# A change to a kernel

A Trainium2 kernel in raw Bass. Each change is traced through the code before it is run; then its result is given, and at the end why.

## The inputs

From the reference program:

~~~python
D_MODEL = 1024
BATCH = 1
SEQ = 512
DEPTH = 1
DEC_BATCH = 8
DEC_SEQ = 4
PAST_LEN = 1024
PAGE_SIZE = 128
GLA_HEADS = 4
GLA_DK = 64
GLA_DV = 128
GLA_GATE_RANK = 16
GLA_TAU = 16.0
GLA_CHUNK = 16
GLA_WIDTH = GLA_HEADS * GLA_DV
NSA_HEADS = 8
NSA_KV_GROUPS = 2
NSA_REP = NSA_HEADS // NSA_KV_GROUPS
NSA_DH = 64
NSA_WIDTH = NSA_HEADS * NSA_DH
KV_WIDTH = NSA_KV_GROUPS * NSA_DH
CMP_STRIDE = 16
CMP_LEN = 2 * CMP_STRIDE
SEL_BLOCK = 64
SEL_PER = SEL_BLOCK // CMP_STRIDE
SEL_TOP_N = 16
WINDOW = 512
Q_BLOCK = 64
D_FF = 2816
CONV_W = 3
RMS_EPS = 1e-6
BIG = 1e30
IN_SIZES = (GLA_HEADS * GLA_DK, GLA_HEADS * GLA_DK, GLA_WIDTH, GLA_GATE_RANK, GLA_WIDTH,
            NSA_WIDTH, KV_WIDTH, KV_WIDTH, KV_WIDTH, KV_WIDTH, KV_WIDTH, KV_WIDTH, 3 * NSA_HEADS)
D_IN = sum(IN_SIZES)
kernel_name = "hymba_gla_nsa_convffn_step"
~~~

The reference program's inputs, by name, type and shape:

~~~text
x_prompt: float32 [1, 512, 1024]
x_sample: float32 [8, 4, 1024]
cache_kv: float32 [1, 80, 128, 4, 2, 64]
cache_win: float32 [1, 8, 512, 2, 2, 64]
state_gla: float32 [1, 8, 4, 64, 128]
state_conv: float32 [1, 8, 2, 2816]
page_table: int32 [8, 8]
c_prompt: float32 [1, 1024]
c_sample: float32 [8, 1024]
norm1: float32 [1, 1024]
norm2: float32 [1, 1024]
w_ada: float32 [1, 1024, 6144]
b_ada: float32 [1, 6144]
w_in: float32 [1, 1024, 2856]
w_gla_a: float32 [1, 16, 256]
b_gla_a: float32 [1, 256]
gla_norm: float32 [1, 512]
q_norm: float32 [1, 64]
kc_norm: float32 [1, 64]
ks_norm: float32 [1, 64]
kw_norm: float32 [1, 64]
w_ck: float32 [1, 32, 64, 64]
w_cv: float32 [1, 32, 64, 64]
nsa_norm: float32 [1, 512]
w_out: float32 [1, 1024, 1024]
w_up: float32 [1, 1024, 2816]
w_gate: float32 [1, 1024, 2816]
conv_w: float32 [1, 3, 2816]
conv_b: float32 [1, 2816]
w_down: float32 [1, 2816, 1024]
~~~

## The kernel

This version passes the check below. Parts that the changes do not touch are left out, as marked.

~~~python
import math
from contextlib import ExitStack
import numpy as np
import concourse.bass as bass
from concourse import mybir
F32 = mybir.dt.float32
I32 = mybir.dt.int32
F32R = mybir.dt.float32r
ALU = mybir.AluOpType
ACT = mybir.ActivationFunctionType
AX = mybir.AxisListType
P = 128
D = 1024
KD = D // P
SEQ = 512
NB = 8
TS = 4
# ... lines 18 to 21 left out
TOK = SEQ + NS
# ... lines 23 to 25 left out
ROWS = [P] * QT + [NS]
# ... lines 27 to 33 left out
G = 2
R = 4
# ... lines 36 to 46 left out
SEQS = 1 + NB
# ... lines 48 to 50 left out
C_GQ, C_GV, C_GA, C_GR, C_NQ, C_KC, C_END = 0, 512, 1024, 1040, 1552, 2064, 2856
Z_GV, Z_Q, Z_KC, Z_VC, Z_KS, Z_VS, Z_KW, Z_VW, Z_NG = 0, 512, 1024, 1152, 1280, 1408, 1536, 1664, 1792
ZW = Z_NG + 3 * G * R
PTW = 1664
STREAM = ([("a", n) for n in range(4)]
          + [("w", C_GA, 528), ("w", 0, 512), ("w", C_GV, 512),
# ... lines 57 to 62 stand in the diff
    for n, item in enumerate(STREAM):
        if item[0] == "a":
            continue
        c0, width = item[1], item[2]
        if c0 == 0:
            units += [("f", n, ("gqk", j), P * j, P) for j in range(4)]
        elif c0 == C_GA:
            units += [("f", n, ("gr", j), 16 + P * j, P) for j in range(4)] + [("g", n, ("ga", 0), 0, 16)]
        else:
            z = 0 if c0 == C_GV else Z_Q + c0 - C_NQ
            units += [("t", n, (z, t), 0, width) for t in range(TILES)]
    return units
LATE = 176
UNITS = projection_units()
EARLY = 14
def constant_columns():
    at, cols = 0, {}
    for name, width in (("ident", P), ("eps", 1), ("fold", BAND), ("tri", P), ("tri16", P), ("stri", NS), ("stri16", NS),
# ... lines 81 to 83 left out
        cols[name] = (at, at + width)
        at += width
    return cols, at
# ... lines 87 to 129 left out
class Steps:
    def __init__(self, eng, sem):
        self.eng, self.sem, self.base, self.n, self.i, self.per = eng, sem, 0, 0, None, 0
    def mark(self, ins):
        ins.then_inc(self.sem, 1)
        self.n += 1
    def settle(self):
        at = self.base + self.n
        self.eng.wait_ge(self.sem, at if self.i is None else self.i * self.per + at)
    def link(self, ins):
        self.mark(ins)
        self.settle()
# ... lines 142 to 146 left out
def hybrid_layer(nc, A, out, cst):
    scr_gate = nc.dram_tensor("scr_gate", (SPT, G * R, TS, 3, TURNS), F32, kind="Internal").ap()
    with ExitStack() as ctx:
        def sb(name, shape, dt=F32):
            return ctx.enter_context(nc.sbuf_tensor(name, shape, dt))
        def sem(name):
            return ctx.enter_context(nc.semaphore(name))
        ctx.enter_context(nc.allow_non_contiguous_dma(reason="small gathers of gates and scalars"))
        twin = [ctx.enter_context(nc.psum_tensor(f"bank{n}", [P, 2, 512], F32)) for n in ("01", "23", "47", "56")]
        bank = [twin[n][:, h, :] for n, h in ((0, 0), (0, 1), (1, 0), (1, 1), (2, 0), (3, 0), (3, 1), (2, 1))]
# ... lines 157 to 167 left out
        with ExitStack() as scope:
            feat, ring, z, gr, qk, room, cs = [scope.enter_context(nc.sbuf_tensor(n, sh, F32)) for n, sh in shapes.items()]
# ... lines 170 to 175 left out
        mod = sb("mod", [P, 6 * KD, SEQS])
        gain = sb("gain", [P, KD, SEQS])
        cols = sb("cols", [P, 74])
# ... lines 179 to 199 left out
        def spread(ap, n):
            return ap.unsqueeze(len(ap.shape)).to_broadcast(list(ap.shape) + [n])
# ... lines 202 to 209 left out
        cond, cexp = at(0, P, rows=SEQS * KD), at(1024, P, rows=SEQS * KD)
# ... lines 211 to 290 left out
        feat_f, qk_f = feat[:, :, :].rearrange("p a b -> p (a b)"), qk[:, :, :].rearrange("p a b -> p (a b)")
# ... lines 292 to 297 left out
                return u_low[0][c], u_high[0][c]
            return u_low[1][0][:, 0:b - a], u_high[1][0][:, 0:b - a]
        def down_tile(s, k):
            c = k // KD
# ... lines 302 to 309 stand in the diff
        ada_out, ada_row, ada_t, mod_ok = map(sem, ("ada_out", "ada_row", "ada_t", "mod_ok"))
        rstd_ok, xn_ok, xn_t, feat_ok, fe_ok, ld_x0 = map(sem, ("rstd_ok", "xn_ok", "xn_t", "feat_ok", "fe_ok", "ld_x0"))
        unit_out, unit_act, unit_dve, samp_out, samp_ok, sr_out, sr_ok = map(
            sem, ("unit_out", "unit_act", "unit_dve", "samp_out", "samp_ok", "sr_out", "sr_ok"))
        qsq_ok, qss_ok, qrs_ok, qn_ok, q_t, qT_ok, k_t, kT_ok, kv_ok = map(
            sem, ("qsq_ok", "qss_ok", "qrs_ok", "qn_ok", "q_t", "qT_ok", "k_t", "kT_ok", "kv_ok"))
        gexp_ok, gate_ok = map(sem, ("gexp_ok", "gate_ok"))
        la_out, la_ok, lal_ok, lag_ok, b_out, dl_ok, ex_ok, glaq_ok = map(
            sem, ("la_out", "la_ok", "lal_ok", "lag_ok", "b_out", "dl_ok", "ex_ok", "glaq_ok"))
        dec_ok, keyc_ok, att_out, att_ok, o_out, o_ok = map(
            sem, ("dec_ok", "keyc_ok", "att_out", "att_ok", "o_out", "o_ok"))
        ld_s0, vm_ok, sg_out, sg_ok = map(sem, ("ld_s0", "vm_ok", "sg_out", "sg_ok"))
        gla_over, ld_wk, ld_wv = map(sem, ("gla_over", "ld_wk", "ld_wv"))
        st, st_y = sem("st"), sem("st_y")
        st_gla, st_gate = sem("st_gla"), sem("st_gate")
        cmp_pe, cmp_dve, cmp_act = map(sem, ("cmp_pe", "cmp_dve", "cmp_act"))
        cs_out, cs_ok, ce_ok, cp_ok, cpt_out, cpt_ok = map(
            sem, ("cs_out", "cs_ok", "ce_ok", "cp_ok", "cpt_out", "cpt_ok"))
        hb_free, hb_ok, s_out, s_ok, e_ok, f_ok, t_out, ta_ok, td_ok = map(
            sem, ("hb_free", "hb_ok", "s_out", "s_ok", "e_ok", "f_ok", "t_out", "ta_ok", "td_ok"))
        pv_out, op_out, osq_ok, ov_ok, ss_out, orr_ok, mg_t = map(
            sem, ("pv_out", "op_out", "osq_ok", "ov_ok", "ss_out", "orr_ok", "mg_t"))
        ld_k = [[sem(f"ld_k{n}{h}") for h in range(2)] for n in range(2)]
        ld_v, v_free, dt_out, dt_act, dt_dve, dq_ok = map(sem, ("ld_v", "v_free", "dt_out", "dt_act", "dt_dve", "dq_ok"))
        da_pe, da_dve, da_act = map(sem, ("da_pe", "da_dve", "da_act"))
        ld_g, mx_act, mx_t, mx_ok = map(sem, ("ld_g", "mx_act", "mx_t", "mx_ok"))
        mgs_ok, mxq_ok = map(sem, ("mgs_ok", "mxq_ok"))
        gs_ok, init_ok = sem("gs_ok"), sem("init_ok")
        ld_w = [sem(f"ld_w{k}") for k in range(2)]
        ld_u = [[sem(f"ld_u{k}{j}") for j in range(2)] for k in range(2)]
        ld_d = [[sem(f"ld_d{k}{c}") for c in range(3)] for k in range(2)]
        w_high_ok, w_split, u_high_ok, u_split, d_high_ok, d_split = map(
            sem, ("w_high_ok", "w_split", "u_high_ok", "u_split", "d_high_ok", "d_split"))
        fh_ok, fl_ok, ah_ok, al_ok = map(sem, ("fh_ok", "fl_ok", "ah_ok", "al_ok"))
        y_ok, res_ok, a_ok = [[sem(f"{n}_ok{k}") for k in range(2)] for n in ("y", "res", "a")]
        y_out, yt_out = map(sem, ("y_out", "yt_out"))
        u_out, cv_ok, cvd_ok, gel_ok = map(sem, ("u_out", "cv_ok", "cvd_ok", "gel_ok"))
        ut_t, ut_ok = sem("ut_t"), sem("ut_ok")
        dve_steps, act_steps = sem("dve_steps"), sem("act_steps")
        ATT = [(r, br, t, g) for r in range(R) for br in range(2) for t in range(QT) for g in range(G)]
# ... lines 350 to 359 left out
        for n, item in enumerate(STREAM):
            mine = [u for u in UNITS if u[1] == n]
            done_a, done_u = done_a + (item[0] == "a"), done_u + len(mine)
            DONE.append((ada_out, done_a) if not mine else (sr_out, 4) if item[1] == 0 else (sr_out, 2) if item[1] == C_GA
                        else (unit_out, done_u - (mine[0][0] == "t")))
        ROWED = [STREAM.index(w) for w in (("w", 0, 512), ("w", C_GA, 528), ("w", C_GV, 512), ("w", C_NQ, 512), ("w", C_KC, 512),
# ... lines 366 to 373 left out
        def w_in_high(n, k):
# ... lines 375 to 377 left out
                return z[:, k, 1024:1536] if k < 5 else cs[:, EC + 2048 + (k - 5) * 512:EC + 2048 + (k - 4) * 512]
            if n == SPLIT[2]:
                return ring[:, 0, k * 512:(k + 1) * 512]
            return at(14000, KD, STREAM[n][2])[:, k, :]
        def w_in_raw(n, k):
# ... lines 383 to 389 stand in the diff
            return bank[(4 if m < 4 else 2 if m < 10 else 5) + m % 2]
        def ada_rows(m):
            if m >= 10:
                return zf[:, 6400 + (m - 10) * 512:6400 + (m - 9) * 512]
            return arow[(0 if m < 4 else 2 if m < 8 else 4) + m % 2]
        def stream_slot(n):
            p = PLACE[n]
            if p == 4:
                return at(14000, KD * 512)
            if p == 5:
                return at(6144, KD * 512)
            if p == 6:
                return zf[:, 2304:2304 + KD * 512]
            return ring[:, p, :] if p < 2 else zf[:, (p - 2) * SLOT:(p - 1) * SLOT]
        def loaded(n):
            if PLACE[n] >= 4:
                return ld_frows, 64 + 16 * (PLACE[n] - 4)
            return ld_place[PLACE[n]], 16 * PLACE[:n + 1].count(PLACE[n])
        KC2_DONE = DONE[ROWED[5]]
        def unit_bank(n):
            return bank[n % 4] if n < EARLY else bank[n % 2]
        def unit_home(unit):
            kind, _, (name, j), _, width = unit
            if kind == "t":
                return z[0:ROWS[j], j, name:name + width]
            return {"gqk": gqk[:, j, 0:SEQ], "ga": gaT[:, 0:SEQ], "gr": gr[:, j, 0:SEQ]}[name]
        PIECES = 7 * SPT
        def piece_home(p):
# ... lines 418 to 420 left out
            half = slice(w // 3 * 512, (w // 3 + 1) * 512)
            blocks = slice(w // 3 * 32, (w // 3 + 1) * 32)
            return dTs[:, s, half] if w % 3 == 2 else dTc[w % 3][:, :, s, blocks]
# ... lines 424 to 435 left out
            return bank[X_BANK[k]][:, 0:SEQ] if k < KD else bank[X_BANK[k]][:, P:P + KD * NS]
        def behind(eng, s, n):
            if n > 0:
                eng.wait_ge(s, n)
# ... lines 440 to 447 stand in the diff
                             A[name].rearrange("l (k p) -> (l k) p", p=P)).then_inc(ld_rows, 16)
            for name, row in (("kc_norm", 64), ("q_norm", 65)):
                for g in range(G):
                    sp.dma_start(rows[row:row + 1, g * DH:(g + 1) * DH], A[name]).then_inc(ld_rows, 16)
            nsa_rows = A["nsa_norm"].rearrange("l (g r d) -> (l r) g d", g=G, r=R)
            for g in range(G):
                sp.dma_start(rows[70:74, g * DH:(g + 1) * DH], nsa_rows[:, g, :]).then_inc(ld_rows, 16)
            w_ada = A["w_ada"].rearrange("l (k p) n -> (l p) k n", p=P)
            w_in = A["w_in"].rearrange("l (k p) n -> (l p) k n", p=P)
            def load_block_weights():
                for kv, name, ld in ((1, "w_cv", ld_wv), (0, "w_ck", ld_wk)):
                    halves = A[name][0].rearrange("(h j) d e -> h d j e", h=2)
# ... lines 460 to 462 left out
            for n, item in enumerate(STREAM):
                former = [m for m in range(n) if PLACE[m] == PLACE[n]]
                if former and PLACE[n] < 5:
                    sp.wait_ge(*DONE[former[-1]])
                if PLACE[n] == 4:
                    sp.wait_ge(xn_ok, TILES)
                if item == ("a", 7):
                    sp.wait_ge(unit_out, 23)
                if item == ("a", 9):
                    sp.wait_ge(*KC2_DONE)
                    load_block_weights()
                if item == ("a", 10):
# ... lines 475 to 483 stand in the diff
                    sp.dma_start(frows[0:16, :],
                                 A["state_conv"].rearrange("l b k f -> (l b k) f")).then_inc(ld_frows, 16)
                    sp.dma_start(frows[16:19, :], A["conv_w"][0]).then_inc(ld_frows, 16)
                    sp.dma_start(frows[19:20, :], A["conv_b"]).then_inc(ld_frows, 16)
                    sp.dma_start(wga[:, :], A["w_gla_a"][0]).then_inc(ld_small, 16)
                    sp.dma_start(bga[:, :], A["b_gla_a"]).then_inc(ld_small, 16)
                    for j, name in enumerate(("ks_norm", "kw_norm")):
                        sp.dma_start(kgain[:, j, :], A[name][0].partition_broadcast(P)).then_inc(ld_small, 16)
                    sp.dma_start(table[:, :],
                                 A["page_table"].rearrange("b n -> (b n)").unsqueeze(0)).then_inc(ld_small, 16)
                    sp.dma_start(cs[:, FIRST:EC], cst[:, FIRST:EC]).then_inc(ld_consts, 16)
            sp.wait_ge(ld_small, 80)
            cache = A["cache_kv"].rearrange("l n p a g d -> (l n) p (a g d)")
            window = A["cache_win"].rearrange("l b (t p) a g d -> (l b) p t (a g d)", p=P)
            def page_numbers(b):
                return [sp.value_load(table[0:1, b * PAGES + n:b * PAGES + n + 1],
                                      min_val=0, max_val=A["cache_kv"].shape[1] - 1) for n in range(PAGES)]
# ... lines 501 to 522 left out
            sp.dma_start(xt, A["x_prompt"].rearrange("b (t p) d -> (b p) t d", p=P)).then_inc(ld_x, 16)
            sp.dma_start(xst, A["x_sample"].rearrange("b t d -> (b t) d")).then_inc(ld_x, 16)
            sp.wait_ge(da_pe, 10 * (TURNS - 1) + 2)
            for n in range(KD):
                s = n % 2
                if n == 4:
                    sp.wait_ge(y_out, 1)
                    for m in (10, 11):
                        at_ = STREAM.index(("a", m))
                        sp.dma_start(stream_slot(at_).rearrange("p (k n) -> p k n", k=KD),
                                     w_ada[:, :, m * 512:(m + 1) * 512]).then_inc(ld_frows, 16)
# ... lines 534 to 549 left out
            w_down = A["w_down"][0].rearrange("(k p) n -> p k n", p=P)
            y_p, y_s = out[0].rearrange("b (t p) d -> (b p) t d", p=P), out[1].rearrange("b t d -> (b t) d")
            def load_down(n):
                for c, (k0, k1) in enumerate(PARTS):
# ... lines 554 to 559 left out
                    sp.dma_start(down_part(n % 2, c)[0].rearrange("p (k n) -> p k n", n=P),
                                 w_down[:, k0:k1, n * P:(n + 1) * P]).then_inc(ld_d[n % 2][c], 16)
            def store_result(n):
                sp.wait_ge(res_ok[n % 2], 2 * (n // 2) + 2)
                col = slice(n * P, (n + 1) * P)
# ... lines 565 to 572 left out
                if n + 2 < KD:
                    load_down(n + 2)
                store_result(n)
            sp.wait_ge(st, 16 * 12)
            sp.wait_ge(st_y, 16 * (2 + 2 * KD))
# ... lines 578 to 584 stand in the diff
        def _(pool):
            kv_p, kv_s, win_p, win_s = out[2], out[3], out[4], out[5]
            pool.dma_start(x[:, 0:QT, :], A["x_prompt"].rearrange("b (t p) d -> (b p) t d", p=P)).then_inc(ld_x0, 16)
            pool.dma_start(x[0:NS, QT, :], A["x_sample"].rearrange("b t d -> (b t) d")).then_inc(ld_x0, 16)
            pool.wait_ge(feat_ok, 6)
            pool.dma_start(win_s[0, :, 0:WIN - TS].rearrange("b k a g d -> b (k a g d)"),
                           A["cache_win"][0, :, TS:WIN].rearrange("b k a g d -> b (k a g d)")).then_inc(st, 16)
# ... lines 592 to 598 left out
            pool.wait_ge(ld_consts, 16)
# ... lines 600 to 615 left out
            pool.wait_ge(ld_consts, 32)
# ... lines 617 to 621 left out
            for b in range(NB):
                pool.dma_start(scr_gate[b % SPT, :, :, :, b // SPT].rearrange("h t j -> t j h"),
                               gates[b * TS:(b + 1) * TS, QT, :].rearrange("t (j h) -> t j h", j=3)).then_inc(st_gate, 16)
# ... lines 625 to 630 left out
            for b in range(NB):
                pool.dma_start(win_s[0, b, WIN - TS:WIN].rearrange("t a g d -> t (a g d)"),
                               z[b * TS:(b + 1) * TS, QT, Z_KW:Z_NG]).then_inc(st, 16)
# ... lines 634 to 660 left out
            def square_sum(n):
                pool.wait_ge(mx_act, TILES + 4 + n)
                pool.tensor_tensor(hacc, hsq[0] if n == 1 else hacc, hsq[n % 2], ALU.add).then_inc(vm_ok, 1)
# ... lines 664 to 680 left out
            src, dst = per_seq(hT[:, :, SEQ:TOK]), per_seq(feat[:, :, SEQ:TOK])
            pool.tensor_tensor(dst, src, spread(gain[:, :, 1:SEQS], TS), ALU.mult).then_inc(vm_ok, 1)
            pool.wait_ge(mx_act, TILES + 4 + KD)
            pool.wait_ge(vm_ok, NB + KD - 1)
            pool.tensor_tensor(feat[:, :, SEQ:TOK], feat[:, :, SEQ:TOK], among(hrs[:, SEQ:TOK], KD), ALU.mult).then_inc(vm_ok, 1)
            pool.wait_ge(vm_ok, NB + KD)
            pool.tensor_tensor(dst, dst, spread(mod[:, 3 * KD:4 * KD, 1:SEQS], TS), ALU.add).then_inc(vm_ok, 1)
# ... lines 688 to 695 left out
        def _(pe):
            def flip(dst, src, n=P):
                return pe.transpose(dst, src, ident[0:n, 0:n])
            pe.wait_ge(ld_const, 16)
            pe.wait_ge(ld_rows, 16 * 10)
            flip(bank[0][:, 0:74], rows, 74).then_inc(cols_t, 1)
            pe.wait_ge(csil_ok, 1)
# ... lines 703 to 712 stand in the diff
            def norm_transposes(turn):
                pe.wait_ge(xn_ok, TILES * (turn + 1))
                norm_columns(turn, 0, 5)
                for k in range(KD):
                    last = flip(bank[6][:, k * NS:(k + 1) * NS], xn[0:NS, QT, k * P:(k + 1) * P], NS)
                last.then_inc(xn_t, 1)
            def ada_group(m):
                n = STREAM.index(("a", m))
                pe.wait_ge(*loaded(n))
                w = stream_slot(n)[:, 0:KD * 512].rearrange("p (k n) -> p k n", k=KD)
                if m == 4:
                    pe.wait_ge(unit_act, EARLY // 2)
                    pe.wait_ge(unit_dve, EARLY // 2)
                if m >= 2:
                    pe.wait_ge(mod_ok, m - 1)
                for k in range(KD):
                    band = slice((k % 4) * BAND, (k % 4 + 1) * BAND)
                    last = pe.matmul(ada_bank(m)[band, :], cT[:, k, :], w[:, k, :],
                                     start=(k < 4), stop=(k >= 4), skip_group_check=True)
                last.then_inc(ada_out, 1)
            def ada_flip(m):
                pe.wait_ge(ada_row, m + 1)
                for e in range(4):
                    last = pe.matmul(ada_bank(m)[:, e * SEQS:(e + 1) * SEQS], ada_rows(m)[:, e * P:(e + 1) * P],
                                     const("fold")[:, 0:SEQS], start=True, stop=True)
                last.then_inc(ada_t, 1)
            def unit_product(u):
                kind, n, dst, c0, width = UNITS[u]
                pe.wait_ge(*loaded(n))
                item = STREAM[n]
                w = stream_slot(n)[:, 0:KD * item[2]].rearrange("p (k n) -> p k n", k=KD)
                if u >= 4:
                    pe.wait_ge(unit_act if u % 2 == 0 else unit_dve, (u - 4) // 2 + 1 if u < EARLY else u // 2)
                b = unit_bank(u)
                if kind == "t" and dst[1] == QT:
                    r = ROWED.index(n)
                    pe.wait_ge(sr_ok, ROW_NTH[r])
                    last = pe.matmul(b[0:NS, 0:width], const("fold"), row_home(r)[:, 0:width], start=True, stop=True)
                elif kind == "g":
                    pe.wait_ge(sr_ok, BAND_NTH)
                    last = pe.matmul(b[0:width, :], const("fold")[:, 0:width], garow, start=True, stop=True)
                elif kind == "t":
                    i, rows_ = SPLIT.index(n), slice(dst[1] * P, (dst[1] + 1) * P)
                    out_ = b[:, 0:width]
                    def low_weights(stop):
                        pe.wait_ge(u_split, i + 1)
                        for k in range(KD):
                            ins = pe.matmul(out_, rounded(qk[:, k, rows_]), rounded(w_in_raw(n, k)),
                                            start=False, stop=(stop and k == KD - 1))
                        return ins
                    def low_features(stop):
                        for k in range(KD):
                            pe.wait_ge(fl_ok, k + 1)
                            ins = pe.matmul(out_, rounded(feat[:, k, rows_]), rounded(w_in_high(n, k)),
                                            start=False, stop=(stop and k == KD - 1))
                        return ins
                    for k in range(KD):
                        pe.wait_ge(fh_ok, k + 1)
                        pe.wait_ge(u_high_ok, KD // 2 * i + k // 2 + 1)
                        pe.matmul(out_, rounded(qk[:, k, rows_]), rounded(w_in_high(n, k)), start=(k == 0), stop=False)
                    if i == 0:
                        low_weights(False)
                        last = low_features(True)
                    else:
                        low_features(False)
                        last = low_weights(True)
                else:
                    for k in range(KD):
# ... lines 781 to 786 stand in the diff
                pe.wait_ge(*loaded(n))
                w = stream_slot(n)[:, 0:KD * item[2]].rearrange("p (k n) -> p k n", k=KD)
                c0 = 16 if item[1] == C_GA else 0
                if c0:
                    for k in range(KD):
                        pe.matmul(bank[6][0:16, 0:NS], w[:, k, 0:16], feat[:, k, SEQ:TOK], start=(k == 0), stop=(k == KD - 1))
                for k in range(KD):
                    band = slice((k % 4) * BAND, (k % 4 + 1) * BAND)
                    last = pe.matmul(bank[ROW_BANK[r]][band, 0:item[2] - c0], feat[:, k, SEQ:TOK], w[:, k, c0:item[2]],
                                     start=(k < 4), stop=(k >= 4), skip_group_check=True)
                last.then_inc(sr_out, 1)
            def gate_rows():
                n = ROWED[1]
                w = stream_slot(n)[:, 0:KD * 528].rearrange("p (k n) -> p k n", k=KD)
                for k in range(KD):
                    band = slice((k % 4) * BAND, (k % 4 + 1) * BAND)
                    last = pe.matmul(bank[4][band, :], w[:, k, 0:BAND], feat[:, k, 0:SEQ],
                                     start=(k < 4), stop=(k >= 4), skip_group_check=True)
                last.then_inc(sr_out, 1)
            def sample_columns(r):
                pe.wait_ge(sr_ok, ROW_NTH[r])
                for j in range(4):
                    dst = bank[7][:, j * NS:(j + 1) * NS] if r == 0 else bank[6][:, (j + 1) * NS:(j + 2) * NS]
                    last = pe.matmul(dst, row_home(r)[:, j * P:(j + 1) * P], const("fold"), start=True, stop=True)
                last.then_inc(samp_out, 1)
            pe.wait_ge(cT_ok, 1)
            ada_group(0)
# ... lines 814 to 828 stand in the diff
                        last = flip(bank[7][:, f * 20:(f + 1) * 20], frows[:, f * P:(f + 1) * P], 20)
                    last.then_inc(conv_t, 1)
                if u == 1:
                    gate_rows()
                if u == 3:
                    pe.wait_ge(feat_ok, 6)
                    pe.wait_ge(mod_ok, 4)
# ... lines 836 to 850 left out
            pe.wait_ge(mod_ok, 4)
            pe.wait_ge(ld_small, 80)
            pe.wait_ge(samp_ok, 2)
            pe.wait_ge(ld_consts, 16)
            pe.wait_ge(sr_ok, 5)
            for t in range(TILES):
                dst = bank[4 + t // 2][0:ROWS[t], (t % 2) * 256:(t % 2 + 1) * 256]
# ... lines 858 to 878 left out
            for step in range(2 * QT):
# ... lines 880 to 895 left out
                if step == 4:
                    pe.wait_ge(mod_ok, 6)
# ... lines 898 to 901 left out
                for hh in range(2):
                    part, head = slice(hh * DK, (hh + 1) * DK), 2 * p + hh
                    v = z[:, t, head * DV:(head + 1) * DV]
                    dst = bank[6 + hh][:, 0:P]
# ... lines 906 to 944 left out
            for half in range(2):
                pe.wait_ge(vm_ok, NB // 2 * (half + 1))
# ... lines 947 to 955 left out
            pe.wait_ge(mod_ok, 8)
# ... lines 957 to 990 left out
            pe.wait_ge(mod_ok, 9)
# ... lines 992 to 1000 left out
            pe.wait_ge(ld_consts, 32)
# ... lines 1002 to 1059 left out
            pe.wait_ge(mod_ok, 10)
# ... lines 1061 to 1116 left out
            def sample_turn(u, following):
# ... lines 1118 to 1165 left out
                if not following:
                    pe.wait_ge(ld_x, 32)
# ... lines 1168 to 1302 left out
            pe.wait_ge(mod_ok, 12)
            for n in range(1, FT):
                s = n % 2
                behind(pe, a_ok[s], n // 2)
                for j in range(2):
                    pe.wait_ge(u_split, US + 2 * n + j + 1)
                    for half in halves:
                        for k in range(KD):
                            w = slice(k * P, (k + 1) * P)
                            last = split_product(span[2 * s + j][:, half], u_high[s][j][:, w], u_low[s][j][:, w],
                                                 qk[:, k, half], feat[:, k, half], k == 0, k == KD - 1)
# ... lines 1314 to 1324 left out
            result_flips(KD - 1)
        @block.scalar
        def _(act_eng):
            a = act_eng
            steps = Steps(a, act_steps)
# ... lines 1330 to 1336 stand in the diff
                for t in range(TILES):
                    m = ROWS[t]
                    steps.link(a.activation(junk[0:m], x[0:m, t, :], ACT.Square, accum_out=nss[0:m, t:t + 1]))
# ... lines 1340 to 1347 stand in the diff
            a.wait_ge(ld_x0, 32)
            a.wait_ge(init_ok, 1)
            norm_roots(0)
            norm(0)
            def unit_out_of_bank(n):
                home = unit_home(UNITS[n])
                a.wait_ge(unit_out, n + 1)
                a.activation(home, unit_bank(n)[0:home.shape[0], 0:home.shape[-1]], ACT.Copy).then_inc(unit_act, 1)
            def sample_rows_out(r):
                n = STREAM[ROWED[r]][2] - (16 if r == 1 else 0)
                a.wait_ge(sr_out, ROW_NTH[r])
                a.activation(row_home(r)[:, 0:n], bank[ROW_BANK[r]][:, 0:n], ACT.Copy).then_inc(sr_ok, 1)
            def weights_high(i):
                n = SPLIT[i]
                a.wait_ge(*loaded(n))
# ... lines 1363 to 1366 left out
            for n in range(0, EARLY, 2):
                unit_out_of_bank(n)
                if n == 2:
# ... lines 1370 to 1372 left out
                    for k in range(KD):
                        a.wait_ge(*normed(0, k))
                        a.activation(rounded(qk[:, k, 0:SEQ]), feat[:, k, 0:SEQ], ACT.Copy).then_inc(fh_ok, 1)
# ... lines 1376 to 1418 left out
            for step in range(2 * QT):
# ... lines 1420 to 1426 left out
                if step == 4:
                    sample_rows_out(5)
                    a.wait_ge(unit_out, 23)
# ... lines 1430 to 1474 left out
            def ada_row_out(m):
                a.wait_ge(ada_out, m + 1)
                a.activation(ada_rows(m), ada_bank(m)[:, :], ACT.Copy).then_inc(ada_row, 1)
# ... lines 1478 to 1515 left out
            def rounded_features(first, last):
                for k in range(first, min(last, KD)):
                    a.wait_ge(mx_ok, k + 1)
                    a.activation(rounded(qk[:, k, 0:SEQ]), feat[:, k, 0:SEQ], ACT.Copy).then_inc(fh_ok, 1)
                if last > KD:
                    a.wait_ge(mx_ok, KD + 2)
                    a.activation(rounded(qk[:, :, SEQ:TOK]), feat[:, :, SEQ:TOK], ACT.Copy).then_inc(fh_ok, 1)
# ... lines 1523 to 1591 left out
            for k in range(KD):
                if k == 2:
                    a.wait_ge(vm_ok, NB + KD + 1)
                    a.activation(rounded(qk[:, :, SEQ:TOK]), feat[:, :, SEQ:TOK], ACT.Copy).then_inc(fh_ok, 1)
                a.wait_ge(feat_ok, 6 + k + 1)
                a.activation(rounded(qk[:, k, 0:SEQ]), feat[:, k, 0:SEQ], ACT.Identity, bias=mod[:, 3 * KD + k, 0:1]).then_inc(fh_ok, 1)
# ... lines 1598 to 1636 left out
        @block.vector
        def _(v):
            steps = Steps(v, dve_steps)
            link = steps.link
            v.memset(nss[:, :], 1.0)
# ... lines 1642 to 1648 stand in the diff
            v.tensor_tensor(cexp, cexp, cond, ALU.mult).then_inc(csil_ok, 1)
            v.wait_ge(cols_t, 1)
            link(v.tensor_copy(cols[:, :], bank[0][:, 0:74]))
            v.tensor_scalar(qgain[:, 0:1], cols[:, 65:66], -DH ** -0.5, None, ALU.mult).then_inc(cols_ok, 1)
            v.wait_ge(cT_t, 1)
            v.tensor_copy(cT[:, :, 0:SEQS],
                          bank[1][:, 0:KD * SEQS].rearrange("p (s k) -> p k s", k=KD)).then_inc(cT_ok, 1)
            def norm_rows(turn):
                v.wait_ge(rstd_ok, turn + 1)
# ... lines 1658 to 1698 stand in the diff
                    v.wait_ge(conv_t, 1)
                    v.tensor_copy(conv[:, :, :], bank[7][:, 0:FT * 20].rearrange("p (f c) -> p f c", c=20)).then_inc(conv_ok, 1)
                if n == 3:
                    v.wait_ge(samp_out, 1)
                    v.tensor_copy(gaT[:, SEQ:TOK], bank[6][0:16, 0:NS])
# ... lines 1704 to 1706 left out
                    for p in range(2):
                        steps.mark(v.tensor_scalar(silu[p], silu[p], 1.0, None, ALU.add))
# ... lines 1709 to 1712 left out
                    for h in range(H):
                        v.scalar_tensor_tensor(out=gr[:, h, :], in0=gr[:, h, :], scalar=cols[:, 66 + h:67 + h],
                                               in1=silu[h // 2][:, h % 2, :], op0=ALU.mult, op1=ALU.mult)
                if n == 7:
                    v.wait_ge(unit_out, 9)
                    v.wait_ge(sr_out, BAND_NTH)
                    for k in range(KD):
                        v.wait_ge(fh_ok, k + 1)
                        v.tensor_tensor(rounded(feat[:, k, 0:SEQ]), feat[:, k, 0:SEQ], high_part(qk[:, k, 0:SEQ]),
# ... lines 1722 to 1769 left out
            v.wait_ge(ld_consts, 16)
# ... lines 1771 to 1773 left out
            for step in range(2 * QT):
# ... lines 1775 to 1788 left out
                else:
                    link(v.tensor_scalar(utmp, U, efac[:, p, t:t + 1], None, ALU.mult))
                    v.scalar_tensor_tensor(out=S[:, p, :], in0=S[:, p, :], scalar=ebl[:, p, t:t + 1], in1=utmp,
                                           op0=ALU.mult, op1=ALU.add).then_inc(o_ok, 1)
# ... lines 1793 to 1803 left out
            def square_sums(job, out_, rows_, *shape):
# ... lines 1805 to 1809 left out
                v.tensor_reduce(out_, src, AX.X, ALU.add).then_inc(qss_ok, 1)
# ... lines 1811 to 1823 left out
            for t in range(TILES):
                m = ROWS[t]
                src = z[0:m, t, Z_Q:Z_KC].rearrange("p (g r d) -> p g r d", g=G, r=R)
                dst = qn[t][0:m].rearrange("p (r g d) -> p g r d", g=G, r=R)
                rs = sq[0:m, t, 0:8].rearrange("p (g r) -> p g r", g=G)
                v.tensor_tensor(dst, src, spread(rs, DH), ALU.mult).then_inc(qn_ok, 1)
# ... lines 1830 to 1835 left out
            for half in range(2):
                v.wait_ge(sg_out, 4 + half)
# ... lines 1838 to 1850 left out
            v.wait_ge(ld_small, 80)
# ... lines 1852 to 1896 left out
            v.wait_ge(ld_consts, 32)
# ... lines 1898 to 1904 left out
            v.tensor_tensor(every, spread(cmn, 32), every, ALU.subtract).then_inc(cs_ok, 1)
            def block_weights():
# ... lines 1907 to 1913 left out
                v.tensor_tensor(every, every, spread(crs, 32), ALU.mult).then_inc(cp_ok, 1)
            def biased(n):
                for u in (2 * n, 2 * n + 1):
# ... lines 1917 to 1922 left out
                    v.tensor_tensor_reduce(sc[u % 8][:, 0:w], bank[u % 4][:, 0:w], hb[:, 2 * r + g, SEQ - w:SEQ], 1.0, 3e38,
                                           ALU.add, ALU.min, smn[:, u % 8:u % 8 + 1]).then_inc(s_ok, 1)
            def gated(n):
                r, br, t, _ = ATT[2 * n]
# ... lines 1927 to 1959 left out
            for k, n in enumerate((2, 3, 5, 6)):
                v.wait_ge(mg_t, k + 1)
                v.tensor_tensor(feat[:, k, 0:SEQ], bank[n][:, :], gr[:, k, 0:SEQ], ALU.mult).then_inc(mx_ok, 1)
            v.wait_ge(orr_ok, 1)
            v.wait_ge(ov_ok, R)
            for r in range(R):
                v.tensor_tensor(feat[:, H + r, 0:SEQ], feat[:, H + r, 0:SEQ], orr, ALU.mult).then_inc(mx_ok, 1)
# ... lines 1967 to 1988 left out
            def sample_turn(u, following):
# ... lines 1990 to 1992 left out
                v.tensor_tensor(dwin[:, 0:WIN], bank[7][0:PR, :], const("wbias", PR), ALU.add).then_inc(da_dve, 1)
# ... lines 1994 to 2007 left out
                v.tensor_tensor_reduce(pc, bank[4][0:PR, 0:NCS], const("dcbias", PR)[:, 0:NCS], 1.0, 3e38,
                                       ALU.add, ALU.min, dsm[:, 0:1]).then_inc(da_dve, 1)
# ... lines 2010 to 2053 left out
                v.scalar_tensor_tensor(out=o, in0=bank[7][0:PR, 2 * P:3 * P],
                                       scalar=mine[:, 0:1].rearrange("p a b -> p (a b)"), in1=o,
                                       op0=ALU.mult, op1=ALU.add).then_inc(da_dve, 1)
# ... lines 2057 to 2061 left out
            def sample_rest(turn):
                v.wait_ge(fh_ok, FH + (9 if turn == 0 else 9 + 3))
# ... lines 2064 to 2072 left out
            v.tensor_tensor(sqs, feat[:, H:KD, SEQ:TOK], feat[:, H:KD, SEQ:TOK], ALU.mult).then_inc(mxq_ok, 1)
            link(v.tensor_tensor(feat[:, H:KD, SEQ:TOK], feat[:, H:KD, SEQ:TOK], spread(cols[:, 66 + H:66 + KD], NS), ALU.mult))
            v.wait_ge(mx_act, TILES + 3)
            v.tensor_tensor(feat[:, H:KD, SEQ:TOK], feat[:, H:KD, SEQ:TOK], among(ors, R), ALU.mult).then_inc(mx_ok, 2)
            def residual(first, n):
# ... lines 2078 to 2085 left out
                v.tensor_tensor(hT[:, n, SEQ:TOK], hT[:, n, SEQ:TOK], stmp[first], ALU.add).then_inc(y_ok[s], 1)
# ... lines 2087 to 2095 left out
            for k in range(KD):
                v.scalar_tensor_tensor(out=feat[:, k, 0:SEQ], in0=hT[:, k, 0:SEQ], scalar=gain[:, k, 0:1], in1=hrs[:, 0:SEQ],
                                       op0=ALU.mult, op1=ALU.mult).then_inc(feat_ok, 1)
            sample_rest(1)
            for k in range(KD):
                v.wait_ge(fh_ok, FH + 9 + k + 1 + (k > 1))
                v.scalar_tensor_tensor(out=rounded(feat[:, k, 0:SEQ]), in0=feat[:, k, 0:SEQ], scalar=mod[:, 3 * KD + k, 0:1],
                                       in1=high_part(qk[:, k, 0:SEQ]), op0=ALU.add, op1=ALU.subtract).then_inc(fl_ok, 1)
# ... lines 2104 to 2108 left out
            for n in range(FT):
# ... lines 2110 to 2122 left out
                v.scalar_tensor_tensor(out=cs_, in0=inp[:, :, 0:4], scalar=taps[:, 16:17], in1=cs_,
                                       op0=ALU.mult, op1=ALU.add).then_inc(cvd_ok, 1)
# ... lines 2125 to 2161 left out
~~~

## The check

Each version is built for the chip and then run in the instruction-level simulator with its race detector on. The run must end, and the outputs must be finite and agree with the reference within bounds. A version can fail by a data race, a semaphore race, a deadlock, NaN or inf, wrong values, a read of memory that it has not written, or a refusal by the build. The simulator fills memory that was never written with NaN and refuses most reads of bytes that still belong to an earlier tile.

## Change 1, to the kernel above

~~~diff
--- before.py
+++ after.py
@@ -57,6 +57,8 @@
              ("w", C_NQ, 512), ("w", C_KC, 512), ("a", 4), ("a", 5), ("a", 6),
              ("w", C_KC + 512, C_END - C_KC - 512), ("a", 7), ("a", 8), ("a", 9), ("a", 10), ("a", 11)])
 SLOT = KD * 528
+GROUP = [0, 2, 1, 3] + list(range(4, 12))
+HALVED = STREAM.index(("w", C_GA, 528))
 PLACE = [0, 1, 2, 3, 0, 1, 0, 1, 4, 0, 0, 1, 1, 0, 0, 0, 5, 6]
 def projection_units():
     units = []
@@ -302,8 +304,8 @@
             low, high = down_part(s, c)
             w = slice((k - PARTS[c][0]) * P, (k - PARTS[c][0] + 1) * P)
             return low[:, w], high[:, w]
-        ld_cond, ld_rows, ld_const, ld_consts, ld_x, ld_frows, ld_small = map(
-            sem, ("ld_cond", "ld_rows", "ld_const", "ld_consts", "ld_x", "ld_frows", "ld_small"))
+        ld_cond_gate, ld_rows, ld_const, ld_consts, ld_x, ld_frows, ld_small = map(
+            sem, ("ld_cond_gate", "ld_rows", "ld_const", "ld_consts", "ld_x", "ld_frows", "ld_small"))
         ld_place = [sem(f"ld_place{n}") for n in range(4)]
         cols_t, cols_ok, cexp_ok, csil_ok, cT_t, cT_ok, conv_t, conv_ok = map(
             sem, ("cols_t", "cols_ok", "cexp_ok", "csil_ok", "cT_t", "cT_ok", "conv_t", "conv_ok"))
@@ -383,7 +385,7 @@
             width = STREAM[n][2]
             return stream_slot(n)[:, k * width:(k + 1) * width]
         def norm_bank(k):
-            return bank[(0, 1, 2, 3, 7, 4, 5, 0)[k]]
+            return bank[(0, 1, 2, 3, 7, 4, 3, 2)[k]]
         def normed(turn, k):
             return (fe_ok, 4 * turn + k // 2 + 1) if k % 2 else (feat_ok, 6 * turn + k // 2 + 1)
         def ada_bank(m):
@@ -440,8 +442,8 @@
         block = ctx.enter_context(nc.Block())
         @block.sync
         def _(sp):
-            sp.dma_start(cond[0:KD, :], A["c_prompt"].rearrange("s (k p) -> (s k) p", p=P)).then_inc(ld_cond, 16)
-            sp.dma_start(cond[KD:SEQS * KD, :], A["c_sample"].rearrange("s (k p) -> (s k) p", p=P)).then_inc(ld_cond, 16)
+            sp.dma_start(cond[0:KD, :], A["c_prompt"].rearrange("s (k p) -> (s k) p", p=P)).then_inc(ld_cond_gate, 16)
+            sp.dma_start(cond[KD:SEQS * KD, :], A["c_sample"].rearrange("s (k p) -> (s k) p", p=P)).then_inc(ld_cond_gate, 16)
             sp.dma_start(cs[:, 0:FIRST], cst[:, 0:FIRST]).then_inc(ld_const, 16)
             for name, first, n in (("norm1", 0, 8), ("norm2", 8, 8), ("b_ada", 16, 48), ("gla_norm", 66, 4)):
                 sp.dma_start(rows[first:first + n, :],
@@ -475,9 +477,13 @@
                     sp.wait_ge(st_gla, 32)
                     sp.dma_start(cs[:, EC:CW], cst[:, EC:CW]).then_inc(ld_consts, 16)
                     break
-                c0, width = (item[1] * 512, 512) if item[0] == "a" else item[1:]
-                sp.dma_start(stream_slot(n)[:, 0:KD * width].rearrange("p (k n) -> p k n", k=KD),
-                             (w_ada if item[0] == "a" else w_in)[:, :, c0:c0 + width]).then_inc(loaded(n)[0], 16)
+                c0, width = (GROUP[item[1]] * 512, 512) if item[0] == "a" else item[1:]
+                into = stream_slot(n)[:, 0:KD * width].rearrange("p (k n) -> p k n", k=KD)
+                if n == HALVED:
+                    sp.dma_start(into[:, 0:KD // 2, :], w_in[:, 0:KD // 2, c0:c0 + width]).then_inc(loaded(n)[0], 16)
+                    sp.dma_start(into[:, KD // 2:KD, :], w_in[:, KD // 2:KD, c0:c0 + width]).then_inc(ld_cond_gate, 16)
+                else:
+                    sp.dma_start(into, (w_ada if item[0] == "a" else w_in)[:, :, c0:c0 + width]).then_inc(loaded(n)[0], 16)
                 if n == 8:
                     sp.dma_start(s0, A["state_gla"].rearrange("l b (p hh) d e -> (l hh d) b p e", p=2)).then_inc(ld_s0, 16)
                 if n == 5:
@@ -578,7 +584,7 @@
             sp.wait_ge(st_gla, 32)
             sp.wait_ge(st_gate, 16 * NB)
             sp.wait_ge(ld_g, 16)
-            for s in (ld_cond, ld_const):
+            for s in (ld_cond_gate, ld_const):
                 sp.wait_ge(s, 16)
             sp.wait_ge(ld_consts, 32)
         @block.gpsimd
@@ -703,10 +709,10 @@
             flip(bank[1][:, 0:KD * SEQS], cexp, KD * SEQS).then_inc(cT_t, 1)
             def norm_columns(turn, first, last):
                 for k in range(first, last):
-                    if k == 5 or k == 6:
-                        pe.wait_ge(mod_ok, k - 2)
-                    if k == 7:
-                        pe.wait_ge(*normed(turn, 0))
+                    if k == 5:
+                        pe.wait_ge(mod_ok, 3)
+                    if k >= 6:
+                        pe.wait_ge(*normed(turn, 9 - k))
                     for t in range(QT):
                         ins = flip(norm_bank(k)[:, t * P:(t + 1) * P], xn[:, t, k * P:(k + 1) * P])
                     ins.then_inc(xn_t, 1)
@@ -781,6 +787,14 @@
                         last = pe.matmul(b[0:width, :], w[:, k, c0:c0 + width], feat[:, k, 0:SEQ],
                                          start=(k == 0), stop=(k == KD - 1))
                 last.then_inc(unit_out, 1)
+            def unit_part(u, k0, k1):
+                _, n, _, c0, width = UNITS[u]
+                w = stream_slot(n)[:, 0:KD * STREAM[n][2]].rearrange("p (k n) -> p k n", k=KD)
+                for k in range(k0, k1):
+                    pe.wait_ge(*normed(0, k))
+                    last = pe.matmul(unit_bank(u)[0:width, :], w[:, k, c0:c0 + width], feat[:, k, 0:SEQ],
+                                     start=(k == 0), stop=(k == KD - 1))
+                return last
             def sample_rows(r):
                 n = ROWED[r]
                 item = STREAM[n]
@@ -814,15 +828,21 @@
             ada_group(1)
             ada_flip(0)
             norm_transposes(0)
-            for m in (2, 3):
-                ada_group(m)
-                ada_flip(m - 1)
+            ada_flip(1)
+            ada_group(2)
+            ada_flip(2)
+            norm_columns(0, 5, KD)
+            ada_group(3)
             ada_flip(3)
-            norm_columns(0, 5, KD)
-            for k in range(KD):
-                pe.wait_ge(*normed(0, k))
+            pe.wait_ge(*loaded(HALVED))
+            unit_part(0, 0, KD // 2)
+            unit_part(1, 0, KD // 2)
+            pe.wait_ge(ld_cond_gate, 48)
             for u in range(EARLY):
-                unit_product(u)
+                if u < 2:
+                    unit_part(u, KD // 2, KD).then_inc(unit_out, 1)
+                else:
+                    unit_product(u)
                 if u == 2:
                     pe.wait_ge(ld_frows, 48)
                     for f in range(FT):
@@ -1330,7 +1350,7 @@
             def root(dst, src, scale):
                 steps.link(a.activation(dst, src, ACT.Ln, bias=eps[0:src.shape[0]], scale=scale))
                 return a.activation(dst, dst, ACT.Exp, scale=-0.5)
-            a.wait_ge(ld_cond, 32)
+            a.wait_ge(ld_cond_gate, 32)
             a.activation(cexp, cond, ACT.Exp, scale=-1.0).then_inc(cexp_ok, 1)
             a.wait_ge(ld_const, 16)
             def norm_roots(turn):
@@ -1340,8 +1360,8 @@
                 root(nss[:, :], nss[:, :], 1.0 / D).then_inc(rstd_ok, 1)
             def norm(turn):
                 first = 3 * KD * turn
-                a.wait_ge(feat_ok, 6 * turn + 1)
                 for k in range(1, KD, 2):
+                    a.wait_ge(cols_ok, 2 + k // 4)
                     a.wait_ge(xn_t, 9 * turn + k + 1 + (k > 4))
                     a.activation(feat[:, k, 0:SEQ], norm_bank(k)[:, :], ACT.Identity, bias=mod[:, first + k, 0:1],
                                  scale=gain[:, k, 0:1]).then_inc(fe_ok, 1)
@@ -1642,7 +1662,7 @@
             steps.mark(v.memset(cT[:, :, :], 0.0))
             v.memset(gss[:, :, :], 1.0)
             v.memset(sq[:, :, :], 1.0).then_inc(init_ok, 1)
-            v.wait_ge(ld_cond, 32)
+            v.wait_ge(ld_cond_gate, 32)
             v.wait_ge(cexp_ok, 1)
             link(v.tensor_scalar(cexp, cexp, 1.0, None, ALU.add))
             link(v.reciprocal(cexp, cexp))
@@ -1658,41 +1678,47 @@
                 for t in range(TILES):
                     m = ROWS[t]
                     v.tensor_scalar(xn[0:m, t, :], x[0:m, t, :], nss[0:m, t:t + 1], None, ALU.mult).then_inc(xn_ok, 1)
-            def norm(turn):
-                first = 3 * KD * turn
-                v.wait_ge(mod_ok, 4 if turn == 0 else 12)
-                link(v.scalar_tensor_tensor(out=gain[:, :, :], in0=mod[:, first + KD:first + 2 * KD, :], scalar=1.0,
-                                            in1=spread(cols[:, KD * turn:KD * (turn + 1)], SEQS),
-                                            op0=ALU.add, op1=ALU.mult))
-                for k in range(0, KD, 2):
-                    v.wait_ge(xn_t, 9 * turn + k + 1 + (k > 4))
-                    v.tensor_scalar(feat[:, k, 0:SEQ], norm_bank(k)[:, :], gain[:, k, 0:1], mod[:, first + k, 0:1],
+            def norm_half(first_k):
+                half = slice(first_k, first_k + KD // 2)
+                v.wait_ge(mod_ok, 2 + first_k // 2)
+                v.scalar_tensor_tensor(out=gain[:, half, :], in0=mod[:, KD + first_k:KD + first_k + KD // 2, :], scalar=1.0,
+                                       in1=spread(cols[:, half], SEQS), op0=ALU.add, op1=ALU.mult).then_inc(cols_ok, 1)
+                v.wait_ge(cols_ok, 2 + first_k // 4)
+                for k in range(first_k, first_k + KD // 2, 2):
+                    v.wait_ge(xn_t, k + 1 + (k > 4))
+                    v.tensor_scalar(feat[:, k, 0:SEQ], norm_bank(k)[:, :], gain[:, k, 0:1], mod[:, k, 0:1],
                                     ALU.mult, ALU.add).then_inc(feat_ok, 1)
-                v.wait_ge(xn_t, 9 * turn + 6)
+            def norm_samples():
+                v.wait_ge(xn_t, 6)
                 src = bank[6][:, 0:KD * NS].rearrange("p (k b t) -> p k b t", k=KD, t=TS)
                 dst = per_seq(feat[:, :, SEQ:TOK])
                 v.tensor_tensor(dst, src, spread(gain[:, :, 1:SEQS], TS), ALU.mult).then_inc(feat_ok, 1)
-                v.wait_ge(feat_ok, 6 * turn + 5)
-                v.tensor_tensor(dst, dst, spread(mod[:, first:first + KD, 1:SEQS], TS), ALU.add).then_inc(feat_ok, 1)
+                v.wait_ge(feat_ok, 5)
+                v.tensor_tensor(dst, dst, spread(mod[:, 0:KD, 1:SEQS], TS), ALU.add).then_inc(feat_ok, 1)
             def ada_row_out(m):
                 v.wait_ge(ada_out, m + 1)
                 v.tensor_copy(ada_rows(m), ada_bank(m)[:, :]).then_inc(ada_row, 1)
             def mod_group(m):
                 v.wait_ge(ada_t, m + 1)
-                v.tensor_tensor(mod[:, 4 * m:4 * m + 4, :],
+                n = GROUP[m]
+                v.tensor_tensor(mod[:, 4 * n:4 * n + 4, :],
                                 ada_bank(m)[:, 0:4 * SEQS].rearrange("p (e c) -> p e c", c=SEQS),
-                                spread(cols[:, 16 + 4 * m:20 + 4 * m], SEQS), ALU.add).then_inc(mod_ok, 1)
+                                spread(cols[:, 16 + 4 * n:20 + 4 * n], SEQS), ALU.add).then_inc(mod_ok, 1)
             def unit_out_of_bank(n):
                 home = unit_home(UNITS[n])
                 v.wait_ge(unit_out, n + 1)
                 v.tensor_copy(home, unit_bank(n)[0:home.shape[0], 0:home.shape[-1]]).then_inc(unit_dve, 1)
             ada_row_out(0)
             norm_rows(0)
-            for m in range(1, 4):
+            ada_row_out(1)
+            mod_group(0)
+            mod_group(1)
+            norm_half(0)
+            for m in (2, 3):
                 ada_row_out(m)
-                mod_group(m - 1)
-            mod_group(3)
-            norm(0)
+                mod_group(m)
+            norm_half(KD // 2)
+            norm_samples()
             for n in range(1, EARLY, 2):
                 unit_out_of_bank(n)
                 if n == 1:
~~~

### Trace

1. The hunks, in order.
- `GROUP = [0, 2, 1, 3, 4..11]` and `HALVED`, which is STREAM index 4 with PLACE 0.
- `ld_cond` is renamed `ld_cond_gate` in four places.
- `norm_bank`: k=6 moves from bank 5 to bank 3, and k=7 from bank 0 to bank 2.
- SP: the ada columns go through GROUP. The load of n=4 splits in two, k 0..3 on `ld_place[0]` and k 4..7 on `ld_cond_gate`.
- PE `norm_columns`: new waits for k≥6. New `unit_part`. The ada and norm order changes, and units 0 and 1 are split over banks 0 and 1.
- ACT `norm`: `feat_ok` wait replaced by `cols_ok`.
- DVE: `norm` becomes `norm_half` and `norm_samples`, `mod_group` uses GROUP, and the order changes.

2. GROUP values. Step m loads `w_ada` columns of `GROUP[m]`, writes `mod[:, 4n:4n+4]` and adds bias `cols[:, 16+4n:20+4n]` with the same n. Step 0 fills mod 0:4, step 1 fills 8:12, step 2 fills 4:8, step 3 fills 12:16. `norm_half(0)` waits `mod_ok` 2 and reads 8:12 (gain) and 0:4 (shift), both written. `norm_half(4)` waits `mod_ok` 4 and reads 12:16 and 4:8. The late loads of m=10, 11 use `m * 512`, and GROUP is the identity there.

3. `ld_cond_gate`. Can the wait for 32 be met by the third DMA instead of both cond loads? The Trainium skill, DMA: Bandwidth & Descriptors, warns that DMAs in flight on one semaphore can fill each other's count. The third DMA is issued behind `sp.wait_ge(*DONE[0])`, which is `ada_out` 1. That follows PE's `cT_ok` wait, DVE's wait for 32, and through `cexp_ok` ACT's wait for 32. Both waits have passed before the third increment exists. PE's wait for 48 needs all three. SP's final wait for 16 comes after SP's `da_pe` wait, downstream of PE's wait for 48, so every increment has landed by then.

4. Halved slot. `loaded(4)` is `ld_place[0]` at 16·2 = 32, now covering k 0..3 only, and there is still one increment per item. `unit_part(u, 0, 4)` reads `w[:, 0:4]` after that wait, and all later PE readers come after `wait_ge(ld_cond_gate, 48)`. The halves cover disjoint columns 0:2112 and 2112:4224.

5. `cols_ok`. All increments are on DVE: qgain gives 1, the first gain half 2, the second 3. DVE waits 2 and then 2+4//4 = 3 before using `gain`. ACT waits 2 for k=1,3 and 3 for k=5,7. The shift `mod[:, k]` reaches ACT through DVE's `mod_ok` wait ahead of that increment. No other waiter on `cols_ok` is printed.

6. Counters. `xn_t` is 1..5 for k=0..4, 6 for the samples, and 7, 8, 9 for k=5, 6, 7, which matches `k + 1 + (k > 4)`. `feat_ok` is 1, 2 (k=0,2), 3, 4 (k=4,6), then 5 and 6 for the samples, as before.

7. Deadlock trace.
- PE: group 0, group 1, flip 0 (`ada_row` 1), transposes (`xn_ok` 5), flip 1 (`ada_row` 2), group 2 (`mod_ok` 1), flip 2 (`ada_row` 3), k=5 (`mod_ok` 3), k=6 (`fe_ok` 2), k=7 (`feat_ok` 2), group 3 (`mod_ok` 2), flip 3.
- DVE: row_out 0, norm_rows, row_out 1, mod 0, mod 1, `norm_half(0)` (`xn_t` 1 and 3), row_out 2, mod 2, row_out 3, mod 3, `norm_half(4)`.
- ACT reaches `fe_ok` 2 with `cols_ok` 2 and `xn_t` 4, both produced before PE's k=6.
Each wait is fed by work that comes earlier in this merged order, so there is no cycle.

8. Bank 4. `ada_bank` gives 4, 5, 4, 5 for m=0..3. Group 2 waits `mod_ok` 1, which is mod 0's read. Flip 2 waits for row_out 2. The k=5 transposes wait `mod_ok` 3, which is mod 2's read. ACT reads k=5 after `xn_t` 7. `gate_rows` overwrites bank 4 at u=1, after `unit_part` waited `normed(0,5)`.

9. Bank 5. Flip 1 follows `ada_row` 2, group 3 waits `mod_ok` 2, flip 3 waits `ada_row` 4, and mod 3 waits `ada_t` 4. No norm column lands there now. The later PE writer is left out. It comes after `normed(0,6)`, `feat_ok` 4, which follows mod 3 and DVE's own `mod_ok` 4 wait.

10. Banks 3 and 2. k=6 overwrites bank 3 after `normed(0,3)`, `fe_ok` 2, ACT's read of k=3. k=7 overwrites bank 2 after `normed(0,2)`, `feat_ok` 2, DVE's read of k=2. The readers cross over, DVE taking bank 3 at `xn_t` 8 and ACT taking bank 2 at `xn_t` 9, each after the other engine's read through PE's wait. Units 2 and 3 then write banks 2 and 3. By then `unit_part(0, 4, 8)` has waited `feat_ok` 4 and `fe_ok` 4, which cover both reads.

11. Banks 0 and 1. `unit_part(0, 0, 4)` waits `feat_ok` 1, DVE's read of k=0 from bank 0, before its `start=True` matmul. Unit 1's first matmul writes bank 1, last read by ACT for k=1. PE waited `fe_ok` 1 inside unit 0's part and `fe_ok` 2 earlier. Could the split break accumulation? The Trainium skill, PSUM — Partial Sum Buffer, states that a first matmul clears the written bits only in its own bank. The two open groups sit in banks 0 and 1, and nothing writes either bank between the halves. `unit_out` still rises 1 then 2 on the closing matmuls. The skipped `u >= 4` wait does not apply to u<2.

12. The removed loop of `normed` waits. The units from 2 up that read all of `feat[:, k, 0:SEQ]` do so after PE has waited on all eight values in `unit_part`. Bank 7 holds k=4, read by DVE at `feat_ok` 3. The conv transposes at u=2 write it after that wait. Bank 6 is read in `norm_samples` at `feat_ok` 5, and u=3 still waits `feat_ok` 6. `norm_samples` reads both gain halves after DVE's `cols_ok` 3 wait.

13. `ada_rows` alternates `arow[0]` and `arow[1]`. Row_out 2 rewrites `arow[0]` after `ada_out` 3, and DVE has already waited `ada_t` 1 for flip 0. Row_out 3 rewrites `arow[1]` after `ada_t` 2. While PE uses `feat[:, 0:4, 0:SEQ]`, ACT and DVE write other k slices or the columns `SEQ:TOK`.

14. No fault was found on the printed lines. The riskiest new access is the k=6 and k=7 transposes into banks 3 and 2 while the first norm half is being evacuated, closed by `pe.wait_ge(*normed(turn, 9 - k))`. Next is the shared `ld_cond_gate`, closed by `sp.wait_ge(*DONE[former[-1]])`. The version is expected to pass.

Verdict before the run: it passes the check (chance of passing: 80 in 100).

### Result

The version passed the check. It also gave the right result on a Trainium2 chip.

## Why change 1 passed

A near version failed with a semaphore race:

~~~text
SemaphoreRace: PE (I-2697) waits for semaphore $107 ld_place0 >= 32, which can be met by SP (I-70) (incremented it to 32) and also by SP (I-71) (incremented it to 48): on hardware the wait may pass after either.
~~~

From that version to this one (the hunks that bear on the fault; 5 others are left out):

~~~diff
--- before.py
+++ after.py
@@ -407,6 +407,5 @@
             if PLACE[n] >= 4:
                 return ld_frows, 64 + 16 * (PLACE[n] - 4)
-            return ld_place[PLACE[n]], 16 * (PLACE[:n + 1].count(PLACE[n])
-                                             + (PLACE[n] == PLACE[HALVED] and n >= HALVED))
+            return ld_place[PLACE[n]], 16 * PLACE[:n + 1].count(PLACE[n])
         KC2_DONE = DONE[ROWED[5]]
         def unit_bank(n):
@@ -480,7 +479,10 @@
                     break
                 c0, width = (GROUP[item[1]] * 512, 512) if item[0] == "a" else item[1:]
-                for k in (slice(0, KD // 2), slice(KD // 2, KD)) if n == HALVED else (slice(0, KD),):
-                    sp.dma_start(stream_slot(n)[:, 0:KD * width].rearrange("p (k n) -> p k n", k=KD)[:, k, :],
-                                 (w_ada if item[0] == "a" else w_in)[:, k, c0:c0 + width]).then_inc(loaded(n)[0], 16)
+                into = stream_slot(n)[:, 0:KD * width].rearrange("p (k n) -> p k n", k=KD)
+                if n == HALVED:
+                    sp.dma_start(into[:, 0:KD // 2, :], w_in[:, 0:KD // 2, c0:c0 + width]).then_inc(loaded(n)[0], 16)
+                    sp.dma_start(into[:, KD // 2:KD, :], w_in[:, KD // 2:KD, c0:c0 + width]).then_inc(ld_cond_gate, 16)
+                else:
+                    sp.dma_start(into, (w_ada if item[0] == "a" else w_in)[:, :, c0:c0 + width]).then_inc(loaded(n)[0], 16)
                 if n == 8:
                     sp.dma_start(s0, A["state_gla"].rearrange("l b (p hh) d e -> (l hh d) b p e", p=2)).then_inc(ld_s0, 16)
@@ -833,8 +835,8 @@
             ada_group(3)
             ada_flip(3)
-            pe.wait_ge(loaded(HALVED)[0], loaded(HALVED)[1] - 16)
+            pe.wait_ge(*loaded(HALVED))
             unit_part(0, 0, KD // 2)
             unit_part(1, 0, KD // 2)
-            pe.wait_ge(*loaded(HALVED))
+            pe.wait_ge(ld_cond_gate, 48)
             for u in range(EARLY):
                 if u < 2:
~~~

The weakest place was the split load of `HALVED`: two DMAs in flight together into one slot, with PE reading the first half early. In the near version both halves incremented `loaded(n)[0]`, which is `ld_place0`, and PE waited for `loaded(HALVED)[1] - 16`, that is 48 − 16 = 32. The load at STREAM index 0 had brought the count to 16, so either half could supply the next 16. The message says so: I-2697 waits for 32, met by I-70 or by I-71, likely the two halves.

The rule comes from the Trainium skill, DMA: Bandwidth & Descriptors: DMAs in flight on one semaphore can fill each other's count, so where a wait takes less than their total and can be met by one of them and also by another, each in-flight buffer needs its own semaphore. The page and the message agree.

The passing version sends the second half to `.then_inc(ld_cond_gate, 16)`. Then `ld_place0` can reach 32 only through the first half, since the next load of that place waits on `DONE[former[-1]]`, and `pe.wait_ge(ld_cond_gate, 48)` needs all three increments on that semaphore. The borrowed semaphore is safe because the second half is issued behind `sp.wait_ge(*DONE[former[-1]])`, `ada_out` at 1, which follows the waits for 32 on ACT and DVE. The near version on a chip: not run.

The trace in hindsight. Steps 3 and 4 decided it: one increment per item on `ld_place[0]` at 32, and the second half counted alone at 48 on `ld_cond_gate`, ordered behind both waits for 32. Step 1 miscounts the rename: the diff changes `ld_cond` to `ld_cond_gate` in five places (the definition, the two loads, SP's final wait, ACT's wait and DVE's wait), not four; no later step rests on that count. Step 14 ranked the bank 3 and bank 2 transposes first, while the fault that the near run shows lies at the halved load's semaphore. Step 9 rested on an unprinted later writer of bank 5, and step 13 took `arow[0]` and `arow[1]` as free of other users without their definition. The pass settles those doubts for the check; the chip run gave the right result.

To carry over. When one load is split into two DMAs so that a consumer can start on the first part, check that each part increments a semaphore whose awaited value only that part can complete. If a semaphore is borrowed for this, check that its earlier waits, or the increments that those waits count, are ordered before the new DMA is issued.
